# A change to a kernel

A Trainium2 kernel in raw Bass. Each change is traced through the code before it is run; then its result is given, and at the end why.

## The inputs

From the reference program:

~~~python
D_MODEL = 1024
BATCH = 1
SEQ = 512
DEPTH = 1
GRID_W = 64
N_MEM = 256
D_HYENA = 512
HYENA_GROUPS = 8
HYENA_ORDER = 2
SHORT_CONV = 3
FILTER_BANDS = 16
FILTER_EMB = 1 + 2 * FILTER_BANDS
FILTER_FF = 64
DECAY_TARGET = 1e-2
FAST_DECAY_PCT = 0.3
SLOW_DECAY_PCT = 1.5
N_Q_HEADS = 8
N_KV_HEADS = 2
HEAD_DIM = 64
D_ATTN = N_Q_HEADS * HEAD_DIM
D_KV = N_KV_HEADS * HEAD_DIM
Q_BLOCK = 128
ROPE_THETA = 10000.0
D_MIX = D_HYENA + D_ATTN
D_IN = (HYENA_ORDER + 1) * D_HYENA + D_ATTN + 2 * D_KV
MEM_HEADS = 4
MEM_HEAD_DIM = 128
D_MEM_ATTN = MEM_HEADS * MEM_HEAD_DIM
N_GROUPS = 4
EXPERTS_PER_GROUP = 4
N_EXPERTS = N_GROUPS * EXPERTS_PER_GROUP
TOP_K = 2
D_EXPERT = 512
EPS = 1e-6
kernel_name = 'hybrid_hyena_gqa_hmoe_encoder'
~~~

The reference program's inputs, by name, type and shape:

~~~text
x: float32 [1, 512, 1024]
mem: float32 [1, 256, 1024]
norm_mix: float32 [1, 1024]
w_in: float32 [1, 1024, 2304]
hyena_short_w: float32 [1, 3, 1536]
hyena_short_b: float32 [1, 1536]
filt_w1: float32 [1, 33, 64]
filt_b1: float32 [1, 64]
filt_w2: float32 [1, 64, 64]
filt_b2: float32 [1, 64]
filt_w3: float32 [1, 64, 2048]
filt_sin_freq: float32 [1, 2, 64]
hyena_skip: float32 [1, 2, 512]
attn_q_norm: float32 [1, 64]
attn_k_norm: float32 [1, 64]
out_norm_hyena: float32 [1, 512]
out_norm_attn: float32 [1, 512]
w_out: float32 [1, 1024, 1024]
norm_xattn: float32 [1, 1024]
norm_mem: float32 [1, 1024]
w_q_mem: float32 [1, 1024, 512]
w_k_mem: float32 [1, 1024, 512]
w_v_mem: float32 [1, 1024, 512]
mem_q_norm: float32 [1, 128]
mem_k_norm: float32 [1, 128]
w_o_mem: float32 [1, 512, 1024]
norm_moe: float32 [1, 1024]
w_router_grp: float32 [1, 1024, 4]
b_router_grp: float32 [1, 4]
w_router_exp: float32 [1, 1024, 16]
b_router_exp: float32 [1, 16]
w_gate: float32 [1, 16, 1024, 512]
w_up: float32 [1, 16, 1024, 512]
w_down: float32 [1, 16, 512, 1024]
~~~

## The kernel

This version passes the check below. Parts that the changes do not touch are left out, as marked.

~~~python
from contextlib import ExitStack
import numpy as np
import concourse.bass as bass
from concourse import mybir
F32 = mybir.dt.float32
F32R = mybir.dt.float32r
I32 = mybir.dt.int32
ALU = mybir.AluOpType
ACT = mybir.ActivationFunctionType
AX = mybir.AxisListType
P = 128
T, D = 512, 1024
TT, KT = T // P, D // P
NM = 256
MT = NM // P
CH = 512
CT = CH // P
HALF = T // 2
NQ, NKV, HD = 8, 2, 64
MH, MHD = 4, 128
# ... lines 21 to 24 left out
EPS = 1e-6
# ... lines 26 to 37 left out
for _name, _n in (("norm_mix", KT), ("norm_xattn", KT), ("norm_mem", KT), ("norm_moe", KT),
                  ("short_w", 3 * 12), ("short_b", 12), ("skip", 2 * CT), ("hyena_norm", CT),
                  ("attn_norm", CT), ("b1", 1), ("b2", 1), ("freq", 2), ("gmq", 1), ("not_first", 1), ("spare", 1), ("token", TT)):
    COLS[_name] = _at
    _at += _n
NCOLS = _at
ROWS = {}
_at = 0
for _name, _n in (("gq", HD), ("gk", HD), ("gmq", MHD), ("gmk", MHD), ("b_router", NG + NE),
                  ("first4", 4), ("expert", NE), ("extra", 8)):
# ... lines 48 to 59 stand in the diff
    jobs = [("mlp", 0)] + [("memT", j) for j in range(KT // 2)] + [("mlp", 1)]
    def filt(o, tiles):
        return [("filt", o, t, way) for t in tiles for way in range(2)]
    def spec(o, f):
        return [("spec", o, f, c) for c in range(4)]
    jobs += [("hT", 0, k) for k in range(KT)] + [("mk", j) for j in range(MT)] + filt(0, range(4))
# ... lines 66 to 69 left out
    for o in range(2):
        jobs += ([("zT", o, k) for k in range(4)] if o else []) + [("fwd", o, f, c) for f in range(2) for c in range(4)]
        jobs += [("u", c) for c in range(8, 12)] if o == 0 else [(key, i) for key in ("q", "kv") for i in range(TT)]
        jobs += [("inv", o, c) for c in range(CT)]
    jobs += [("kT", 0), ("kT", 1), ("qT", 0), ("qT", 1)]
    n = TT * NQ
    jobs += [("S", s) for s in range(AHEAD)]
    for s in range(-2, n):
        if s >= 0 and s % TT == 1:
            jobs += [("O", s // TT)]
        if s + 2 + AHEAD < n:
            jobs += [("S", s + 2 + AHEAD)]
        if s + 2 < n:
            jobs += [("PT", s + 2)]
        if s in OT_STEPS:
            jobs += [("OT", OT_STEPS.index(s))]
        if s in KT_STEPS:
            jobs += [("kT", 2 + KT_STEPS.index(s))]
        if s in QT_STEPS:
            jobs += [("qT", 2 + QT_STEPS.index(s))]
        if s in HN_STEPS:
            jobs += [("hn", HN_STEPS.index(s))]
        if s in HR_STEPS:
            jobs += [("hr", HR_STEPS.index(s))]
    jobs += [("OT", NQ - 1)]
    jobs += [("yT", k) for k in range(CT)]
# ... lines 96 to 105 left out
    jobs += [("mo", h) for h in range(MH)]
# ... lines 107 to 110 left out
    jobs += [("count",), ("records",), ("gates",)]
    return jobs
def build(nc, a, out, xn_dram, y_dram):
    with ExitStack() as ctx:
        base = nc.sbuf_base + (-nc.sbuf_base) % 64
        used = []
        def at(name, kb, shape, dt=F32):
            return nc.alloc_sbuf_tensor_at(name, shape, dt, offset=base + int(kb * KB))
# ... lines 119 to 160 left out
        q_split = at("q_split", 136, [P, TT, NQ, 2, HD], F32R)
        k_split = at("k_split", 160, [P, TT, NKV, 3, HD], F32R)
        qT = at("qT", 104, [P, NQ, T], F32R)
        kT = at("kT", 88, [P, NKV, 2, T], F32R)
        v_split = at("v_split", 192, [P, TT, NKV, 2, HD], F32R)
        mkT = at("mkT", 168, [P, MH, NM])
        x2 = at("x2", 120, [P, TT, D])
        yT_hi = at("yT_hi", 136, [P, KT, T], F32R)
        yT_lo = at("yT_lo", 64, [P, KT, T], F32R)
        att = at("att", 152, [P, TT, 512])
# ... lines 171 to 174 left out
        inv_wide = at("inv_wide", 176, [P, TT, CT, 2, HD])
# ... lines 176 to 178 left out
        y_sq = at("y_sq", 176, [P, CT, CH])
        xn = at("xn", 136, [P, TT, D])
        mq = at("mq", 152, [P, TT, 512])
        mqT = at("mqT", 160, [P, MH, T])
        mpT = at("mpT", 176, [P, MH, MT, T])
        moT_hi = at("moT_hi", 104, [P, MH, T], F32R)
        moT_lo = at("moT_lo", 112, [P, MH, T], F32R)
# ... lines 186 to 224 left out
        blk = at("blk", 202, [P, P])
        tri = at("tri", 202.5, [P, P])
        small = at("small", 203, [P, 400])
        banks = [ctx.enter_context(nc.psum_tensor(f"bank{b}", [P, 512], F32)) for b in range(8)]
        def sem(name):
            return ctx.enter_context(nc.semaphore(name))
        jobs = psum_jobs()
        number, place, uses = {}, {}, [0] * 8
        turn, first_s = 0, jobs.index(("S", 0))
        tail_s = jobs.index(("yT", 0))
        last_s = max(n for n, j in enumerate(jobs) if j[0] == "PT")
# ... lines 236 to 242 stand in the diff
                number[j] = len(number)
                b = 7
            elif j[0] == "mk":
                number[j] = len(number)
                b = 6 + j[1]
            elif j[:2] == ("hT", 0):
                number[j] = len(number)
                b, turn = j[2] % 6, 0
            elif j[0] == "yT":
                number[j] = len(number)
                b = (6, 7, after[4], after[5])[j[1]]
            elif j[:2] == ("wout", 0):
# ... lines 255 to 257 left out
            else:
                number[j] = len(number)
                span = 6 if first_s <= n <= last_s else 8
# ... lines 261 to 267 left out
        def bank(job):
            return banks[place[job][0]]
        def wait_filled(eng, job):
            eng.wait_ge(filled, number[job] + 1)
        def free(ins, job):
            ins.then_inc(freed[place[job][0]], 1)
        def wait_freed(eng, job):
            eng.wait_ge(freed[place[job][0]], place[job][1] + 1)
# ... lines 276 to 294 left out
        s_z = sem("z_ready")
# ... lines 296 to 299 left out
        s_ms = sem("head_sums_ready")
        s_hrms = sem("head_rms_ready")
# ... lines 302 to 315 left out
        s_ysq = sem("y_square_ready")
# ... lines 317 to 319 left out
        s_att = sem("att_normed")
# ... lines 321 to 340 left out
        dchain, achain, pchain = sem("dve_step"), sem("act_step"), sem("pool_step")
# ... lines 342 to 358 left out
        def count(b, j):
# ... lines 360 to 365 left out
        def row(name):
            lo, hi = ROWS[name]
# ... lines 368 to 405 left out
        splits += [("yT", k) for k in range(CT)] + [("hT", 1, k) for k in range(KT)] + [("mo", h) for h in range(MH)]
# ... lines 407 to 410 left out
        NSEQ = TT * NQ
        def column(s):
            return NQ * (s % TT) + s // TT
        def pair_half(buf, s):
            return buf[:, s // 2 % 2, :, (s % 2) * P:(s % 2 + 1) * P]
        def out_head(h):
            return att[:, :, h * HD:(h + 1) * HD]
# ... lines 418 to 420 left out
        def _(sp_):
# ... lines 422 to 441 left out
            for n, m in ((1, ones), (2, blk), (3, tri)):
# ... lines 443 to 448 left out
            for n in range(NSLOT + 1, len(pieces)):
                load_piece(n)
                if n == last_piece["kv"] + NSLOT:
                    wait_freed(sp_, ("inv", 1, CT - 1))
                    sp_.wait_ge(s_z, 2 * CT)
# ... lines 454 to 460 left out
            wait_freed(sp_, ("mo", MH - 1))
# ... lines 462 to 479 left out
            def expert_load(b, q, c):
                e = sp_.value_load(e_tab[0:1, bass.ds(b, 1)], min_val=0, max_val=NE - 1)
                sp_.wait_ge(s_used, (count(b - 2, 3), count(b - 2, 7), count(b - 1, 11))[c])
# ... lines 483 to 498 left out
        def _(pool):
            steps = [0]
            def link(ins):
                steps[0] += 1
                ins.then_inc(pchain, 1)
                pool.wait_ge(pchain, steps[0])
# ... lines 505 to 513 stand in the diff
                link(pool.tensor_tensor(x3, x3, small[:, 40 + MH * j:44 + MH * j].unsqueeze(2).to_broadcast([P, MH, MHD]), ALU.mult))
                pool.tensor_tensor(x3, x3, row("gmk").unsqueeze(1).to_broadcast([P, MH, MHD]), ALU.mult).then_inc(s_mkn, 1)
            def out_square(h):
                wait_freed(pool, ("OT", h))
                if h >= 2:
                    pool.wait_ge(s_oss, h - 1)
                pool.tensor_tensor(o_sq[:, h % 2], out_head(h), out_head(h), ALU.mult).then_inc(s_osq, 1)
# ... lines 521 to 526 left out
            pool.tensor_copy(inv_wide[:].rearrange("p t c w d -> p (t c w) d"),
                             small[:, 280:312].unsqueeze(2).to_broadcast([P, 8 * TT, HD])).then_inc(s_hwide, 1)
            for h in range(3, NQ):
# ... lines 530 to 541 left out
            def gather(b, q):
                if isinstance(b, int):
                    index = rec_i[:, b:b + 1]
                    if b >= 2:
                        pool.wait_ge(s_t, 2 * b - 2)
                else:
                    index = gather_i[:, q, :]
                    pool.wait_ge(s_t, 2 * b - 2)
                    pool.tensor_copy(index, rec_i[:, bass.ds(b, 1)]).then_inc(s_gi, 1)
                    pool.wait_ge(s_gi, b - 3)
                    pool.sem_inc(waited_pool, 1)
                pool.indirect_dma_start(hg[q][:], None, xn_dram, bass.IndirectOffsetOnAxis(ap=index, axis=0),
# ... lines 554 to 588 left out
        def _(act):
            steps = [0]
            def link(ins):
                steps[0] += 1
                ins.then_inc(achain, 1)
                act.wait_ge(achain, steps[0])
# ... lines 595 to 598 left out
            eps = small[:, 395:396]
            def rms(src, first, n, count):
                for i in range(n):
                    act.activation(fb_flat, src[:, i, :], ACT.Square, accum_out=small[:, first + i:first + i + 1])\
                        .then_inc(s_sq, 1)
                    act.wait_ge(s_sq, count - n + i + 1)
                act.activation(small[:, 16 + first:16 + first + n], small[:, first:first + n], ACT.Sqrt,
                               bias=eps, scale=1.0 / D).then_inc(s_rms, 1)
            act.wait_ge(ld["cols"], 16)
            link(act.activation(eps, col("token"), ACT.Copy, scale=0.0, bias=EPS))
# ... lines 609 to 624 left out
            def head_rms(first, n, width, count, floor=None):
                act.wait_ge(s_ms, count)
                act.activation(small[:, first:first + n], small[:, first:first + n], ACT.Sqrt, bias=eps if floor is None else floor,
                               scale=1.0 / width).then_inc(s_hrms, 1)
            def weight_hi(lo, n):
                for m in range(lo, lo + n):
                    act.wait_ge(ring_ld[ring(m)], 16 * ring_turn(m))
                    if reuses(m):
                        wait_used(act, m - NSLOT)
                    act.activation(w_hi[ring(m)][:], w_raw[ring(m)][:], ACT.Copy).then_inc(s_wh, 1)
            def split_hi(job, dst, scale=1.0):
                wait_filled(act, job)
                act.activation(dst, bank(job)[:], ACT.Copy, scale=scale).then_inc(s_hi, 1)
            def centre_tap(lo):
                for c in range(lo, lo + 4):
                    job = ("u", c)
                    wait_filled(act, job)
                    act.activation(u[:, c, :].rearrange("p (two m) -> p two m", two=2),
                                   bank(job)[:].rearrange("p (m two) -> p two m", two=2), ACT.Identity,
                                   bias=col("short_b", c), scale=col("short_w", 12 + c)).then_inc(s_conv, 1)
            def evac(key, n, dst, scale=None):
                for j in range(n):
# ... lines 647 to 649 left out
                    free(act.activation(out_, bank((key, j))[:, 0:out_.shape[1]], ACT.Copy, scale=by), (key, j))
# ... lines 651 to 662 left out
            for j in range(KT // 2):
                job = ("memT", j)
                wait_filled(act, job)
                for c in range(2):
                    k = 2 * j + c
                    ins = act.activation(memT_hi[:, k, :], bank(job)[:, c * NM:(c + 1) * NM], ACT.Copy, scale=col("norm_mem", k))
                ins.then_inc(s_hi, 1)
            sine(0, a1)
            weight_hi(0, 3)
# ... lines 672 to 677 left out
            weight_hi(3, 1)
# ... lines 679 to 685 left out
            weight_hi(4, 3)
            abs_pair(0, 0)
            abs_pair(0, 1)
            weight_hi(7, 1)
# ... lines 690 to 692 left out
            weight_hi(8, 3)
# ... lines 694 to 698 left out
            weight_hi(11, 1)
            abs_pair(1, 3)
            weight_hi(12, 2)
            centre_tap(0)
            evac_odd(("spec", 1, 0))
            weight_hi(14, 1)
# ... lines 705 to 707 left out
            weight_hi(15, 2)
            act.wait_ge(ld["rows"], 16)
            act.activation(row("gq"), row("gq"), ACT.Copy, scale=HD ** -0.5).then_inc(s_gq, 1)
            weight_hi(17, 1)
            centre_tap(4)
            weight_hi(18, 1)
            evac_odd(("fwd", 0, 0))
            evac_odd(("fwd", 0, 1))
            weight_hi(19, 3)
            centre_tap(8)
            weight_hi(22, 1)
# ... lines 719 to 721 left out
            head_rms(40, MT * MH, MHD, 1)
            weight_hi(23, 3)
            for i in range(TT):
# ... lines 725 to 728 left out
                act.activation(q_sq[:, i, :], bank(job)[:], ACT.Square).then_inc(s_qsq, 1)
                free(act.activation(qkv[:, i, 0:512], bank(job)[:], ACT.Copy), job)
# ... lines 731 to 742 left out
            head_rms(230, TT * NKV, HD, 2)
# ... lines 744 to 746 left out
                ins = act.activation(k_split[:, :, :, w, :], qkv[:, :, 512:640].rearrange("p i (g d) -> p i g d", d=HD), ACT.Copy)
            ins.then_inc(s_khi, 1)
            q_split_hi(3, 5)
            def kT_evac(j):
                wait_filled(act, ("kT", j))
                free(act.activation(kT[:, j // 2, j % 2, :], bank(("kT", j))[:], ACT.Copy), ("kT", j))
# ... lines 753 to 758 stand in the diff
                act.activation(small[:, 280:312], small[:, 280:312], ACT.Sqrt, bias=eps, scale=1.0 / HD).then_inc(s_hroot, 1)
            kT_evac(0)
            kT_evac(1)
            qT_evac(0)
            head_rms(240, TT * NQ, HD, 3)
            act.activation(small[:, 398:399], eps, ACT.Exp)
            qT_evac(1)
            def gqa_exp(s):
                act.wait_ge(s_max, s + 1)
                if s >= NPR:
                    wait_filled(act, ("PT", s - NPR))
                c0 = column(s)
                free(act.activation(pr[:, s % NPR, :], bank(("S", s))[:], ACT.Exp, bias=small[:, 100 + c0:101 + c0],
                                    scale=small[:, 240 + c0:241 + c0],
                                    accum_out=small[:, 140 + c0:141 + c0]), ("S", s))
            def gqa_pt_hi(s):
                wait_filled(act, ("PT", s))
                if s >= NPR:
                    act.wait_ge(s_asq, s // 2 - 1)
                act.activation(pair_half(pT_hi, s), bank(("PT", s))[:].rearrange("p (k n) -> p k n", k=4), ACT.Copy).then_inc(s_phi, 1)
            def out_copy(h):
                act.wait_ge(s_asq, 2 * h + 2)
                if h >= 2:
                    wait_filled(act, ("OT", h - 2))
                free(act.activation(oT[:, h % 2, :], bank(("O", h))[:], ACT.Copy), ("O", h))
            def out_rows(h):
# ... lines 785 to 790 stand in the diff
                gqa_pt_hi(s)
                if s + AHEAD < NSEQ:
                    gqa_exp(s + AHEAD)
                if s % TT == 0 and s > 0:
                    out_copy(s // TT - 1)
                if s - 1 in OT_STEPS:
                    out_rows(OT_STEPS.index(s - 1))
                if s - 1 in KT_STEPS:
# ... lines 799 to 812 stand in the diff
            def tile_norm(first, jobkey, count, i):
                wait_freed(act, (jobkey, 0, i))
                wait_freed(act, (jobkey, 1, i))
                act.activation(fb_flat, x2[:, i, :], ACT.Square, accum_out=small[:, first + i:first + i + 1])\
                    .then_inc(s_sq, 1)
                act.wait_ge(s_sq, count + i + 1)
                act.activation(small[:, 16 + first + i:17 + first + i], small[:, first + i:first + i + 1], ACT.Sqrt,
                               bias=eps, scale=1.0 / D).then_inc(s_rms, 1)
            weight_hi(35, 2)
            for j in range(2):
                wait_filled(act, ("mkT", j))
                free(act.activation(mkT[:, 2 * j:2 * j + 2, :].rearrange("p h m -> p (h m)"), bank(("mkT", j))[:], ACT.Copy),
# ... lines 825 to 829 left out
            weight_hi(37, 2)
            act.wait_ge(s_xn, TT + 2)
            evac("mq", TT, lambda i: mq[:, i, :], 24)
            def mqT_evac(i):
                job = ("mqT", i)
                wait_filled(act, job)
                free(act.activation(mqT[:, :, i * P:(i + 1) * P], bank(job)[:].rearrange("p (h n) -> p h n", h=MH), ACT.Copy,
# ... lines 837 to 843 stand in the diff
            def mem_exp(s):
                i, hp = s // 2, s % 2
                act.wait_ge(s_max, NSEQ + s + 1)
                if s >= NPR:
                    wait_filled(act, ("MPT", s - NPR))
                for c in range(2):
                    ins = act.activation(pr[:, s % NPR, c * NM:(c + 1) * NM], bank(("MS", s))[:, c * NM:(c + 1) * NM], ACT.Exp,
                                         bias=small[:, 180 + 2 * s + c:181 + 2 * s + c],
                                         scale=small[:, 40 + MH * i + 2 * hp + c:41 + MH * i + 2 * hp + c],
                                         accum_out=small[:, 200 + 2 * s + c:201 + 2 * s + c])
                free(ins, ("MS", s))
            def mem_pt(s):
# ... lines 856 to 858 left out
                free(act.activation(mpT[:, 2 * hp:2 * hp + 2, :, i * P:(i + 1) * P],
# ... lines 860 to 866 left out
            weight_hi(39, 3)
            for h in range(MH):
# ... lines 869 to 888 left out
            def hi_part(b, slot_, part, j):
                if not isinstance(b, int) or count(b, j) > NHI:
                    act.wait_ge(s_used, count(b, j) - NHI)
                act.activation(e_hi[buffer(b, j)][:], slot[slot_][:, 1024 * part:1024 * (part + 1)], ACT.Copy).then_inc(s_ehi, 1)
            def hi_parts(b, q, lo, hi):
                for j in range(lo, hi):
                    kind, part = j // 4, j % 4
                    slot_ = 3 * q + kind if kind < 2 else 3 * (1 - q) + 2
                    act.wait_ge(w_ld[slot_], (b - q) * 8 + 16 if kind < 2 else (b + q) * 8)
                    hi_part(b, slot_, part, j)
# ... lines 899 to 907 left out
            def silu(b):
                act.wait_ge(s_used, count(b, 3))
# ... lines 910 to 915 left out
            def out_evac(b, q, used):
                act.wait_ge(s_used, used)
                act.wait_ge(s_meta, b + 1)
                act.activation(eo[q][:, 0:512], banks[5][:], ACT.Copy, scale=meta_g[:, q, :])
                act.activation(eo[q][:, 512:D], banks[6][:], ACT.Copy, scale=meta_g[:, q, :]).then_inc(s_oa, 1)
            def turn(b, q):
# ... lines 922 to 925 left out
                if not isinstance(b, int) or b >= 2:
                    out_evac(b - 2, q, count(b - 1, 11))
# ... lines 928 to 969 left out
        def _(dve):
            steps = [0]
            def link(ins):
                steps[0] += 1
                ins.then_inc(dchain, 1)
                dve.wait_ge(dchain, steps[0])
            def range_reduce(j):
# ... lines 977 to 984 left out
                hi = 6.28125
# ... lines 986 to 990 left out
            def weight_lo(lo, n):
                for m in range(lo, lo + n):
                    dve.wait_ge(s_wh, m + 1)
                    slot_ = ring(m)
                    dve.tensor_tensor(w_lo[slot_][:], w_raw[slot_][:], w_hi[slot_][:].bitcast(F32), ALU.subtract)\
                        .then_inc(s_wl, 1)
            def split_lo(job, dst, hi, scale):
                dve.wait_ge(s_hi, splits.index(job) + 1)
# ... lines 999 to 1002 left out
            for j in range(KT // 2):
                job = ("memT", j)
                dve.wait_ge(s_hi, splits.index(job) + 1)
# ... lines 1006 to 1017 left out
            dve.reciprocal(small[:, 16:18], small[:, 16:18]).then_inc(s_xn, 1)
# ... lines 1019 to 1119 left out
            ins.then_inc(s_ms, 1)
# ... lines 1121 to 1123 left out
            def pointwise(o, f, weights=()):
                if o == 1 and f == 0:
                    wait_filled(dve, ("inv", 0, CT - 1))
# ... lines 1127 to 1157 left out
            def gated(o, c):
                n = CT * o + c
                wait_freed(dve, ("inv", o, c))
                dve.scalar_tensor_tensor(u[:, c, :], u[:, c, :], small[:, 60 + n:61 + n], u[:, CT * (o + 1) + c, :],
                                         ALU.mult, ALU.mult).then_inc(s_z, 1)
            def qk(i):
                return qkv[:, i, 0:640].rearrange("p (h d) -> p h d", d=HD)
            def roped(i, keys_done):
                x3 = qk(i)[:, 0:NQ, :]
                t3 = rope_tmp[:, 0:NQ * HD].rearrange("p (h d) -> p h d", d=HD)
                link(dve.tensor_tensor(x3, x3, row("gq").unsqueeze(1).to_broadcast([P, NQ, HD]), ALU.mult))
                x5 = qkv[:, i, 0:NQ * HD].rearrange("p (h s w d) -> p h s w d", s=2, w=2, d=HD // 4)
                t5 = rope_tmp[:, 0:NQ * HD].rearrange("p (h s w d) -> p h s w d", s=2, w=2, d=HD // 4)
                sn = rope[:, 1, i, :].rearrange("p (s w d) -> p s w d", s=2, w=2)
                for w in range(2):
                    for s in range(2):
                        ins = dve.tensor_tensor(t5[:, :, s, w, :], x5[:, :, s, 1 - w, :],
                                                sn[:, s, w, :].unsqueeze(1).to_broadcast([P, NQ, HD // 4]), ALU.mult)
                link(ins)
                link(dve.tensor_tensor(x3, x3, rope[:, 0, i, :].unsqueeze(1).to_broadcast([P, NQ, HD]), ALU.mult))
# ... lines 1178 to 1180 left out
            weight_lo(19, 1)
            pointwise(0, 1)
            weight_lo(20, 2)
            outer_taps(8)
            for c in range(CT):
# ... lines 1186 to 1188 left out
            weight_lo(22, 1)
            pointwise(1, 0)
            weight_lo(23, 1)
# ... lines 1192 to 1195 left out
            weight_lo(25, 1)
            dve.wait_ge(s_ms, 1)
            def keys_roped():
                x4 = qkv[:, :, NQ * HD:(NQ + NKV) * HD].rearrange("p i (h d) -> p i h d", d=HD)
                x6 = qkv[:, :, NQ * HD:(NQ + NKV) * HD].rearrange("p i (h s w d) -> p i h s w d", s=2, w=2, d=HD // 4)
# ... lines 1201 to 1205 left out
                link(dve.tensor_tensor(x4, x4, inv.unsqueeze(3).to_broadcast([P, TT, NKV, HD]), ALU.mult))
                link(dve.tensor_tensor(x4, x4, row("gk").unsqueeze(1).unsqueeze(1).to_broadcast([P, TT, NKV, HD]), ALU.mult))
                for w in range(2):
                    for s in range(2):
                        ins = dve.tensor_tensor(t6[:, :, :, s, w, :], x6[:, :, :, s, 1 - w, :],
                                                sn[:, :, s, w, :].unsqueeze(2).to_broadcast([P, TT, NKV, HD // 4]), ALU.mult)
                link(ins)
                link(dve.tensor_tensor(x4, x4, cs.unsqueeze(2).to_broadcast([P, TT, NKV, HD]), ALU.mult))
# ... lines 1214 to 1221 left out
            keys = qkv[:, :, NQ * HD:(NQ + NKV) * HD].rearrange("p i (h d) -> p i h d", d=HD)
            sq = rope_tmp[:, 0:512].rearrange("p (i h d) -> p i h d", i=TT, d=HD)
            link(dve.tensor_tensor(sq, keys, keys, ALU.mult))
            dve.tensor_reduce(small[:, 230:238], rope_tmp[:, 0:512].rearrange("p (h d) -> p h d", d=HD), AX.X, ALU.add)\
                .then_inc(s_ms, 1)
            dve.wait_ge(s_ms, 2)
# ... lines 1228 to 1234 left out
            dve.wait_ge(s_hrms, 2)
            link(dve.reciprocal(small[:, 230:238], small[:, 230:238]))
# ... lines 1237 to 1244 left out
            dve.tensor_reduce(small[:, 240:272], q_sq[:].rearrange("p i (h d) -> p (i h) d", d=HD), AX.X, ALU.add).then_inc(s_ms, 1)
            for c in range(CT):
                skipped(1, c)
            dve.wait_ge(s_hrms, 3)
            dve.reciprocal(small[:, 240:272], small[:, 240:272]).then_inc(s_qinv, 1)
            def hyena_inverse():
                dve.wait_ge(s_hroot, 1)
                dve.reciprocal(small[:, 280:312], small[:, 280:312]).then_inc(s_hrec, 1)
            def hyena_norm(c):
                job = ("hr", c)
                wait_filled(dve, job)
                free(dve.scalar_tensor_tensor(u[:, c, :], u[:, c, :], col("hyena_norm", c), bank(job)[:], ALU.mult, ALU.mult), job)
                wait_freed(dve, job)
                in_time = u[:, c, :].rearrange("p (two m) -> p m two", two=2)
                def pairs(ap):
                    return ap.rearrange("p (m two) -> p m two", two=2)
                link(dve.tensor_copy(pairs(yT_hi[:, c, :]), in_time))
                dve.tensor_tensor(pairs(yT_lo[:, c, :]), in_time, pairs(yT_hi[:, c, :].bitcast(F32)), ALU.subtract)\
                    .then_inc(s_yh, 1)
# ... lines 1264 to 1270 stand in the diff
                top = small[:, 100 + c0:101 + c0]
                link(dve.tensor_reduce(top, bank(("S", s))[:], AX.X, ALU.max, negate=True))
                dve.tensor_tensor(top, top, small[:, 240 + c0:241 + c0], ALU.mult).then_inc(s_max, 1)
            def gqa_lo(s):
                job = ("PT", s)
                dve.wait_ge(s_phi, s + 1)
                free(dve.tensor_tensor(pair_half(pT_lo, s), bank(job)[:].rearrange("p (k n) -> p k n", k=4),
                                       pair_half(pT_hi, s).bitcast(F32), ALU.subtract), job)
# ... lines 1279 to 1284 stand in the diff
            dve.wait_ge(s_hrms, 1)
            dve.reciprocal(small[:, 40:48], small[:, 40:48]).then_inc(s_minv, 1)
            dve.wait_ge(s_vhi, 1)
            dve.tensor_tensor(v_split[:, :, :, 1, :], qkv[:, :, 640:768].rearrange("p i (g d) -> p i g d", d=HD),
                              v_split[:, :, :, 0, :].bitcast(F32), ALU.subtract).then_inc(s_vlo, 1)
            for s in range(NSEQ):
                if s + AHEAD + 1 < NSEQ:
                    gqa_max(s + AHEAD + 1)
                gqa_lo(s)
                if GATED_STEP <= s < GATED_STEP + CT:
# ... lines 1295 to 1322 stand in the diff
                    wait_filled(dve, job)
                    xs = x2[:, i, h * 512:(h + 1) * 512]
                    free(dve.tensor_tensor(xs, xs, bank(job)[:], ALU.add), job)
            dve.wait_ge(ld["x2"], 16 * TT)
            for k in range(CT):
                split_lo(("yT", k), yT_lo[:, CT + k, :], yT_hi[:, CT + k, :], col("attn_norm", k))
            weight_lo(29, 3)
            residual("wout", 0)
            weight_lo(32, 4)
            residual("wout", 1)
            weight_lo(36, 1)
# ... lines 1334 to 1336 left out
            dve.reciprocal(small[:, 24:28], small[:, 24:28]).then_inc(s_xn, 1)
            weight_lo(37, 2)
            for i in range(TT):
                wait_freed(dve, ("mq", i))
                ins = head_sums(mq[:, i, :].rearrange("p (h d) -> p h d", d=MHD),
                                att_sq[:].rearrange("p (h d) -> p h d", d=MHD), small[:, 40 + MH * i:44 + MH * i])
# ... lines 1343 to 1349 stand in the diff
            def mem_max(s):
                wait_filled(dve, ("MS", s))
                c0 = 40 + MH * (s // 2) + 2 * (s % 2)
                top = small[:, 180 + 2 * s:182 + 2 * s]
                link(dve.tensor_reduce(top, bank(("MS", s))[:].rearrange("p (h m) -> p h m", h=2), AX.X, ALU.max, negate=True))
                dve.tensor_tensor(top, top, small[:, c0:c0 + 2], ALU.mult).then_inc(s_max, 1)
            def mem_probs(s):
# ... lines 1357 to 1359 left out
                link(dve.reciprocal(small[:, 224:226], small[:, 200 + 2 * s:202 + 2 * s]))
# ... lines 1361 to 1370 left out
            weight_lo(39, 3)
            for h in range(MH):
                split_lo(("mo", h), moT_lo[:, h, :], moT_hi[:, h, :], 1.0)
            def R(lo, n):
                return rt[:, lo:lo + n]
            def R3(lo, w, n=TT):
                return rt[:, lo:lo + n * w].rearrange("p (t w) -> p t w", w=w)
            def bc(x, w):
                return x.unsqueeze(2).to_broadcast([P, TT, w])
            def tile_residual(i, h):
# ... lines 1381 to 1383 left out
                free(dve.tensor_tensor(xs, xs, bank(job)[:], ALU.add), job)
            def x2T_lo(i, halves=range(2)):
                for h in halves:
                    job = ("x2T", i, h)
                    dve.wait_ge(s_hi, splits.index(job) + 1)
                    at_ = (slice(None), slice(4 * h, 4 * h + 4), slice(i * P, (i + 1) * P))
                    free(dve.tensor_tensor(hT_lo[at_], bank(job)[:].rearrange("p (k n) -> p k n", k=4), hT_hi[at_].bitcast(F32),
                                           ALU.subtract), job)
            def tile_xn(i):
                dve.wait_ge(s_rms, 2 + TT + i + 1)
                link(dve.reciprocal(small[:, 28 + i:29 + i], small[:, 28 + i:29 + i]))
# ... lines 1395 to 1397 left out
            def tile_logits(i):
# ... lines 1399 to 1402 left out
                free(dve.scalar_tensor_tensor(lg[:, i, :], bank(job)[:, 0:20], r, part_, ALU.mult, ALU.add), job)
# ... lines 1404 to 1406 left out
            link(dve.tensor_tensor(scaled, wr[:], cols[:, c0:c0 + KT].unsqueeze(2).to_broadcast([P, KT, NG + NE]), ALU.mult))
# ... lines 1408 to 1412 left out
            dve.tensor_tensor(less[:], iota[:, 0:NE].unsqueeze(1).to_broadcast([P, NE, NE]),
                              iota[:, 0:NE].unsqueeze(2).to_broadcast([P, NE, NE]), ALU.is_lt)
# ... lines 1415 to 1449 left out
            first4 = row("first4").unsqueeze(1).to_broadcast([P, TT, 4])
            def first_only(dst, x, top, scratch, scratch1):
                link(dve.tensor_tensor(dst, x, bc(top, 4), ALU.is_equal))
# ... lines 1453 to 1475 left out
            for t in range(TT):
                dve.tensor_tensor(E12[:, t], ohg[:, t, :].unsqueeze(2).to_broadcast([P, NG, EPG]),
                                  both4[:, t, :].unsqueeze(1).to_broadcast([P, NG, EPG]), ALU.mult).then_inc(s_oh, 1)
# ... lines 1479 to 1508 left out
            hi, xsel, places, blocks = R(780, 8), R(800, 8), R(820, 8), R(840, 8)
# ... lines 1510 to 1566 left out
            def lo_part(b, slot_, part, j):
                dve.wait_ge(s_ehi, count(b, j))
# ... lines 1569 to 1586 left out
            def act_mul(b):
                dve.wait_ge(s_silu, b + 1)
                dve.wait_ge(s_used, count(b, 7))
# ... lines 1590 to 1592 left out
            def actT_lo(b, hi=gaT_hi, dst=gaT_lo):
                dve.wait_ge(s_ahi, b + 1)
                dve.tensor_tensor(dst[:], banks[4][:], hi[:].bitcast(F32), ALU.subtract).then_inc(s_alo, 1)
# ... lines 1596 to 1634 left out
        def _(pe):
# ... lines 1636 to 1670 left out
            def chunk_jobs(name, act_hi, act_lo, weights_first=False, width=512, part=slice(None), split=None, filler=None):
                for n in range(first_piece[name], last_piece[name] + 1)[part]:
                    _, k0, nk, _, jobs_ = pieces[n]
                    if filler and n == filler[0]:
                        constant_products(filler[1], filler[2])
                    pe.wait_ge(s_wl, n + 1)
                    wh, wl = piece_view(w_hi, n), piece_view(w_lo, n)
                    for j, job in enumerate(jobs_):
                        if k0 == 0:
                            open_bank(pe, job)
                        tile_ = slice(j * P, (j + 1) * P)
                        for kk in range(nk):
                            k = k0 + kk
                            if split and j == 0:
                                wait_freed(pe, split(k))
                            final = n == last_piece[name] and kk == nk - 1
                            for m, (act_, w_) in enumerate(((act_hi, wh), (act_hi, wl), (act_lo, wh))):
                                if weights_first:
                                    left, right = w_[:, kk, tile_], act_[:, k, :]
                                else:
                                    left, right = act_[:, k, tile_], w_[:, kk, :]
                                ins = pe.matmul(bank(job)[:, 0:width], left, right, start=(k == 0 and m == 0),
                                                stop=(final and m == 2))
                            if final:
                                done(ins)
                    if not final:
                        ins.then_inc(ring_used, 1)
# ... lines 1698 to 1703 left out
            def l1_job(o):
# ... lines 1705 to 1709 left out
                for c in range(CT):
# ... lines 1711 to 1723 left out
            def z_jobs(o):
                for k in range(4):
                    if k == 0:
                        if o == 0:
                            for c in range(CT):
                                wait_freed(pe, ("u", c))
                        else:
                            constant_products(("zT", 1, 0), 7)
                            pe.wait_ge(s_z, CT)
                    transposes(("zT", o, k), [u[:, c, k * P:(k + 1) * P] for c in range(CT)])
# ... lines 1734 to 1739 left out
            chunk_jobs("mk", memT_hi, memT_lo, part=slice(0, 3), split=lambda k: ("memT", k // 2))
            hT_jobs(0, x_in, lambda k: pe.wait_ge(s_xn, TT))
            chunk_jobs("mk", memT_hi, memT_lo, part=slice(3, 4), split=lambda k: ("memT", k // 2))
# ... lines 1743 to 1745 left out
            chunk_jobs("mv", memT_hi, memT_lo)
# ... lines 1747 to 1753 left out
            chunk_jobs("v", hT_hi, hT_lo, weights_first=True)
# ... lines 1755 to 1758 left out
            chunk_jobs("g1", hT_hi, hT_lo, weights_first=True)
            l1_job(1)
            def fwd_jobs(o):
                for f in range(2):
                    for c in range(4):
# ... lines 1764 to 1773 left out
                        for k in range(2):
                            hi, lo = (d[:, k, c, f * P:(f + 1) * P] for d in (dft_hi, dft_lo))
                            z_h, z_l = zt_hi[:, 2 * par + k, :], zt_lo[:, 2 * par + k, :]
                            pairs += [(hi, z_h), (lo, z_h), (hi, z_l)]
                        done(accumulate(job, bank(job)[:], pairs))
            def inv_jobs(o):
# ... lines 1780 to 1784 left out
                for c in range(CT):
# ... lines 1786 to 1793 left out
            chunk_jobs("g2", hT_hi, hT_lo, weights_first=True)
# ... lines 1795 to 1797 left out
            chunk_jobs("q", hT_hi, hT_lo)
            chunk_jobs("kv", hT_hi, hT_lo, width=256)
# ... lines 1800 to 1806 left out
            kT_job(0)
            kT_job(1)
            pe.wait_ge(s_qlo, TT)
            for h in range(2):
                qT_job(h)
            def hyena_sums(n):
# ... lines 1813 to 1820 stand in the diff
                    pe.wait_ge(s_hwide, 1)
                transposes(("hr", c), [inv_wide[:, t, c].rearrange("p w d -> p (w d)") for t in range(TT)])
            def score(s):
                i, h = s % TT, s // TT
                job = ("S", s)
                open_bank(pe, job)
                if i == 0:
                    wait_freed(pe, ("qT", h))
                if s in (0, NSEQ // 2):
                    for part in range(2):
                        wait_freed(pe, ("kT", 2 * (h // 4) + part))
                done(accumulate(job, bank(job)[:], [(qT[:, h, i * P:(i + 1) * P], kT[:, h // 4, part, :]) for part in range(2)]))
            def pt(s):
                if s < len(FILL):
                    constant_products(("PT", s), FILL[s])
                wait_freed(pe, ("S", s))
                transposes(("PT", s), [pr[:, s % NPR, k * P:(k + 1) * P] for k in range(4)])
            def pv(j):
# ... lines 1839 to 1844 left out
                for s in (2 * j, 2 * j + 1):
                    wait_freed(pe, ("PT", s))
# ... lines 1847 to 1852 left out
            def out_T(h):
                job = ("OT", h)
# ... lines 1855 to 1861 left out
            def output_tile(n, j):
                _, k0, nk, _, jobs_ = pieces[n]
                pe.wait_ge(s_wl, n + 1)
                pe.wait_ge(s_yh, k0 + nk)
                wh, wl = piece_view(w_hi, n), piece_view(w_lo, n)
                job = jobs_[j]
                if k0 == 0:
                    open_bank(pe, job)
                tile_ = slice(j * P, (j + 1) * P)
                for kk in range(nk):
                    k = k0 + kk
                    pe.matmul(bank(job)[:], yT_hi[:, k, tile_], wh[:, kk, :], start=(k == 0), stop=False)
                    pe.matmul(bank(job)[:], yT_hi[:, k, tile_], wl[:, kk, :], start=False, stop=False)
                    ins = pe.matmul(bank(job)[:], yT_lo[:, k, tile_], wh[:, kk, :], start=False, stop=False)
                if j == TT - 1:
                    ins.then_inc(ring_used, 1)
            wo0 = first_piece["wo0"]
            for s in range(AHEAD):
                score(s)
            for s in range(-2, NSEQ):
                if s + 2 + AHEAD < NSEQ:
                    score(s + 2 + AHEAD)
                if s + 2 < NSEQ:
                    pt(s + 2)
                if s in OT_STEPS:
                    out_T(OT_STEPS.index(s))
                if s in KT_STEPS:
                    kT_job(2 + KT_STEPS.index(s))
                if s in QT_STEPS:
                    qT_job(2 + QT_STEPS.index(s))
                if s in HN_STEPS:
                    hyena_sums(HN_STEPS.index(s))
                if s in HR_STEPS:
                    hyena_inverse_T(HR_STEPS.index(s))
                for m in range(2 * (s - NSEQ) + 6, 2 * (s - NSEQ) + 8):
                    if m >= 0:
# ... lines 1898 to 1910 stand in the diff
                transposes(("mkT", j), [mk[:, m, h * MHD:(h + 1) * MHD] for h in (2 * j, 2 * j + 1) for m in range(MT)])
            hT_jobs(1, x2, residual_done("wout"))
            chunk_jobs("wq", hT_hi, hT_lo, split=lambda k: ("hT", 1, k))
            for i in range(TT):
                wait_freed(pe, ("mq", i))
                transposes(("mqT", i), [mq[:, i, h * MHD:(h + 1) * MHD] for h in range(MH)])
# ... lines 1917 to 1940 left out
            for h in range(MH):
                job = ("mo", h)
                open_bank(pe, job)
                done(accumulate(job, bank(job)[:], [(mv[:, k, h * MHD:(h + 1) * MHD], mpT[:, h, k, :]) for k in range(MT)]))
            def wom_tile(i, h):
# ... lines 1946 to 1948 left out
                for n in (n0, n0 + 1):
                    pe.wait_ge(s_wl, n + 1)
                    wh, wl = piece_view(w_hi, n), piece_view(w_lo, n)
                    for kk in range(2):
# ... lines 1953 to 1955 left out
                        tile_ = slice(i * P, (i + 1) * P)
                        pe.matmul(bank(job)[:], moT_hi[:, k, tile_], wh[:, kk, :], start=(k == 0), stop=False)
                        pe.matmul(bank(job)[:], moT_hi[:, k, tile_], wl[:, kk, :], start=False, stop=False)
                        ins = pe.matmul(bank(job)[:], moT_lo[:, k, tile_], wh[:, kk, :], start=False, stop=(k == MH - 1))
# ... lines 1960 to 1964 left out
            def router_half(i, h):
# ... lines 1966 to 1968 left out
                tile_ = slice(i * P, (i + 1) * P)
# ... lines 1970 to 1977 left out
            def keep_clock(dst, n):
                for _ in range(n):
                    pe.matmul(dst, ones_r[:], ones_r[:].unsqueeze(1).to_broadcast([P, 4, P]), start=True, stop=True)
# ... lines 1981 to 1998 left out
            job = ("count",)
# ... lines 2000 to 2036 left out
            def gate_up(b, q):
# ... lines 2038 to 2047 left out
                for j in range(8):
# ... lines 2049 to 2052 left out
                    kind, part = j // 4, j % 4
                    pe.wait_ge(s_elo, count(b, j))
# ... lines 2055 to 2070 left out
            def down(b, q, turn_, parts=range(4)):
# ... lines 2072 to 2074 left out
                for k in parts:
                    pe.wait_ge(s_elo, count(turn_, 8 + k))
# ... lines 2077 to 2104 left out
            for half in range(2):
                for k in range(4):
                    pe.wait_ge(s_elo, count(nb, k))
# ... lines 2108 to 2196 left out
~~~

## The check

Each version is built for the chip and then run in the instruction-level simulator with its race detector on. The run must end, and the outputs must be finite and agree with the reference within bounds. A version can fail by a data race, a semaphore race, a deadlock, NaN or inf, wrong values, a read of memory that it has not written, or a refusal by the build. The simulator fills memory that was never written with NaN and refuses most reads of bytes that still belong to an earlier tile. The race detector takes semaphore waits and drains, with what follows from them, as order. Queue order serves between TensorE's matmuls and transposes, except in the row-tile case below; on another engine it does not order a compute instruction's write after an earlier compute instruction's read, whatever the distance. It also counts as data races, when nothing orders them, two engines on one PSUM bank and 32-partition quadrant, reads included; two matmuls from different row tiles of one tiling mode into one bank and quadrant; and two Pool instructions in which different Q7 cores both read or both write the same 16 partitions, the cores being counted from each operand's start partition. A wait on an engine's compute instruction covers its earlier compute instructions. Most reads of SBUF or PSUM bytes last written under another tensor's name are refused, padding included.

## Change 1, to the kernel above

~~~diff
--- before.py
+++ after.py
@@ -48,12 +48,14 @@
     ROWS[_name] = (_at, _at + _n)
     _at += _n
 NROWS = _at
-HR_STEPS = [20, 21, 23, 24]
+HR_STEPS = [16, 20, 24, 28]
 GATED_STEP = 1
-HN_STEPS = [7, 11, 12, 15]
+HN_STEPS = [8, 12]
 MK_STEP = 9
-QT_STEPS = [1, 3, 9, 13, 17, 19]
-KT_STEPS = [5, 8]
+QT_STEPS = [1, 5, 9, 11, 13, 15]
+KT_STEPS = [3, 7]
+EARLY = NQ - 2
+EARLY_STEP = TT * EARLY + 5
 OT_STEPS = [TT * h + 6 for h in range(NQ - 1)]
 FILL = [3, 3, 2, 2] + [1] * 6
 def psum_jobs():
@@ -236,7 +238,7 @@
         for n, j in enumerate(jobs):
             if j[0] == "O":
                 b = 6
-            elif first_s < n < tail_s and j[0] not in ("S", "PT"):
+            elif first_s < n < tail_s and j[0] in ("OT", "hn", "hr"):
                 number[j] = len(number)
                 b = 7
             elif j[0] == "gates":
@@ -505,9 +507,6 @@
             pool.memset(a2[FF:P, 0:1], 0.0).then_inc(s_w3, 1)
             pool.wait_ge(s_qinv, 1)
             pool.tensor_tensor(ident_pair[:], ident[:, 0:HD], ident[:, HD:P], ALU.add).then_inc(s_pair, 1)
-            for c in range(CT):
-                pool.wait_ge(s_z, CT + c + 1)
-                pool.tensor_tensor(y_sq[:, c, :], u[:, c, :], u[:, c, :], ALU.mult).then_inc(s_ysq, 1)
             def mk_normed(j):
                 pool.wait_ge(s_minv, 1)
                 x3 = mk[:, j, :].rearrange("p (h d) -> p h d", d=MHD)
@@ -753,6 +752,9 @@
             def qT_evac(h):
                 wait_filled(act, ("qT", h))
                 free(act.activation(qT[:, h, :], bank(("qT", h))[:], ACT.Copy), ("qT", h))
+            def y_square(c):
+                act.wait_ge(s_z, CT + c + 1)
+                act.activation(y_sq[:, c, :], u[:, c, :], ACT.Square).then_inc(s_ysq, 1)
             def hyena_root():
                 for n in range(len(HN_STEPS)):
                     wait_freed(act, ("hn", n))
@@ -785,6 +787,10 @@
                 job = ("OT", h)
                 wait_filled(act, job)
                 free(act.activation(out_head(h), bank(job)[:, 0:TT * HD].rearrange("p (i d) -> p i d", i=TT), ACT.Copy), job)
+            def out_root(lo, hi, count):
+                top = small[:, 340:340 + TT * NQ].rearrange("p (i h) -> p i h", h=NQ)[:, :, lo:hi]
+                act.wait_ge(s_ms, count)
+                act.activation(top, top, ACT.Sqrt, scale=1.0 / HD).then_inc(s_hrms, 1)
             for s in range(AHEAD):
                 gqa_exp(s)
             for s in range(NSEQ):
@@ -799,14 +805,18 @@
                     kT_evac(2 + KT_STEPS.index(s - 1))
                 if s - 1 in QT_STEPS:
                     qT_evac(2 + QT_STEPS.index(s - 1))
-                if s == HN_STEPS[-1] + 2:
+                if GATED_STEP < s <= GATED_STEP + CT:
+                    y_square(s - GATED_STEP - 1)
+                if s == HN_STEPS[-1] + 1:
                     hyena_root()
-                if s in (11, 14, 17):
-                    weight_hi(26 + (s - 11) // 3, 1)
-            act.activation(small[:, 398:399], eps, ACT.Sqrt)
+                if s in (8, 10, 19):
+                    weight_hi(26 + (8, 10, 19).index(s), 1)
+                if s == EARLY_STEP:
+                    act.activation(small[:, 398:399], eps, ACT.Sqrt)
+                    out_root(0, EARLY, 4)
             out_copy(NQ - 1)
             out_rows(NQ - 1)
-            head_rms(340, TT * NQ, HD, 4, floor=0.0)
+            out_root(EARLY, NQ, 5)
             for k in range(CT):
                 split_hi(("yT", k), yT_hi[:, CT + k, :], col("attn_norm", k))
             weight_hi(29, 6)
@@ -837,7 +847,7 @@
                                     scale=col("gmq")), job)
             for i in range(TT - 1):
                 mqT_evac(i)
-            head_rms(40, TT * MH, MHD, 5)
+            head_rms(40, TT * MH, MHD, 6)
             act.activation(small[:, 398:399], eps, ACT.Exp)
             mqT_evac(TT - 1)
             act.wait_ge(s_mqn, 1)
@@ -1264,7 +1274,7 @@
             def hyena_sums(n):
                 job = ("hn", n)
                 wait_filled(dve, job)
-                free(dve.tensor_copy(small[:, 280 + 8 * n:288 + 8 * n], bank(job)[:, 0:8]), job)
+                free(dve.tensor_copy(small[:, 280 + 16 * n:296 + 16 * n], bank(job)[:, 0:16]), job)
             def gqa_max(s):
                 wait_filled(dve, ("S", s))
                 c0 = column(s)
@@ -1279,6 +1289,22 @@
             def out_sums(h):
                 dve.wait_ge(s_osq, h + 1)
                 return dve.tensor_reduce(small[:, 340:372].rearrange("p (i h) -> p i h", h=NQ)[:, :, h], o_sq[:, h % 2], AX.X, ALU.add)
+            def heads(base, lo, hi):
+                return small[:, base:base + TT * NQ].rearrange("p (i h) -> p i h", h=NQ)[:, :, lo:hi]
+            def out_roots(lo, hi):
+                bottom, top = heads(140, lo, hi), heads(340, lo, hi)
+                for k in range(TT * lo, TT * hi):
+                    wait_freed(dve, ("S", k))
+                link(dve.tensor_tensor(bottom, bottom, bottom, ALU.mult))
+                dve.scalar_tensor_tensor(top, bottom, EPS * HD, top, ALU.mult, ALU.add).then_inc(s_ms, 1)
+            def out_normed(lo, hi, roots):
+                top = heads(340, lo, hi)
+                dve.wait_ge(s_hrms, roots)
+                link(dve.reciprocal(top, top))
+                for h in range(lo, hi, 2):
+                    o4 = att[:, :, h * HD:(h + 2) * HD].rearrange("p i (h d) -> p i h d", d=HD)
+                    dve.tensor_tensor(o4, o4, heads(340, h, h + 2).unsqueeze(3).to_broadcast([P, TT, 2, HD]), ALU.mult)\
+                        .then_inc(s_att, 1)
             dve.wait_ge(s_qinv, 1)
             for s in range(AHEAD + 1):
                 gqa_max(s)
@@ -1295,28 +1321,23 @@
                     gated(1, s - GATED_STEP)
                 if s - 1 in HN_STEPS:
                     hyena_sums(HN_STEPS.index(s - 1))
-                if s == HN_STEPS[-1] + 3:
+                if s == HN_STEPS[-1] + 1:
                     hyena_inverse()
-                if s in (12, 15, 19):
-                    weight_lo(26 + (12, 15, 19).index(s), 1)
+                if s in (10, 12, 22):
+                    weight_lo(26 + (10, 12, 22).index(s), 1)
                 if s - 3 in OT_STEPS:
                     out_sums(OT_STEPS.index(s - 3)).then_inc(s_oss, 1)
-                if s - 2 in HR_STEPS:
-                    hyena_norm(HR_STEPS.index(s - 2))
-            for k in range(NSEQ):
-                wait_freed(dve, ("S", k))
-            link(dve.tensor_tensor(small[:, 140:172], small[:, 140:172], small[:, 140:172], ALU.mult))
+                if s - 1 in HR_STEPS:
+                    hyena_norm(HR_STEPS.index(s - 1))
+                if s == EARLY_STEP:
+                    out_roots(0, EARLY)
+                if s == EARLY_STEP + 1:
+                    out_normed(0, EARLY, 4)
             for h in (NQ - 2, NQ - 1):
                 ins = out_sums(h)
             link(ins)
-            dve.scalar_tensor_tensor(small[:, 340:372], small[:, 140:172], EPS * HD, small[:, 340:372], ALU.mult, ALU.add)\
-                .then_inc(s_ms, 1)
-            dve.wait_ge(s_hrms, 4)
-            link(dve.reciprocal(small[:, 340:372], small[:, 340:372]))
-            for i in range(TT):
-                o3 = att[:, i, :].rearrange("p (h d) -> p h d", d=HD)
-                dve.tensor_tensor(o3, o3, small[:, 340 + NQ * i:340 + NQ * (i + 1)].unsqueeze(2).to_broadcast([P, NQ, HD]),
-                                  ALU.mult).then_inc(s_att, 1)
+            out_roots(EARLY, NQ)
+            out_normed(EARLY, NQ, 5)
             def residual(jobkey, h):
                 for i in range(TT):
                     job = (jobkey, h, i)
@@ -1343,7 +1364,7 @@
                 if i < TT - 1:
                     link(ins)
             ins.then_inc(s_ms, 1)
-            dve.wait_ge(s_hrms, 5)
+            dve.wait_ge(s_hrms, 6)
             link(dve.reciprocal(small[:, 40:56], small[:, 40:56]))
             link(dve.tensor_scalar(small[:, 40:56], small[:, 40:56], MHD ** -0.5, None, ALU.mult))
             dve.tensor_copy(small[0:1, 397:398], small[0:1, 40:41]).then_inc(s_mqn, 1)
@@ -1813,8 +1834,9 @@
                 job = ("hn", n)
                 open_bank(pe, job)
                 pe.wait_ge(s_ysq, CT)
-                for c in range(CT):
-                    ins = pe.matmul(bank(job)[:, 2 * c:2 * c + 2], y_sq[:, c, n * P:(n + 1) * P], blk[:, 0::HD], start=True, stop=True)
+                for m in range(2 * CT):
+                    t, c = divmod(2 * CT * n + m, CT)
+                    ins = pe.matmul(bank(job)[:, 2 * m:2 * m + 2], y_sq[:, c, t * P:(t + 1) * P], blk[:, 0::HD], start=True, stop=True)
                 done(ins)
             def hyena_inverse_T(c):
                 if c == 0:
@@ -1898,13 +1920,17 @@
                         output_tile(wo0 + m // TT, m % TT)
                 if s >= 0 and s % 2 == 1:
                     pv(s // 2)
-            for j in range(2, TT):
-                output_tile(wo0 + 1, j)
+            output_tile(wo0 + 1, 2)
             out_T(NQ - 1)
-            pe.wait_ge(s_att, TT)
-            for k in range(CT):
+            output_tile(wo0 + 1, 3)
+            def yT_job(k):
+                pe.wait_ge(s_att, k + 1)
                 transposes(("yT", k), [att[:, i, k * P:(k + 1) * P] for i in range(TT)])
-            chunk_jobs("wo0", yT_hi, yT_lo, part=slice(2, None), split=lambda k: ("yT", k - CT))
+            for k in range(CT - 1):
+                yT_job(k)
+            chunk_jobs("wo0", yT_hi, yT_lo, part=slice(2, 3), split=lambda k: ("yT", k - CT))
+            yT_job(CT - 1)
+            chunk_jobs("wo0", yT_hi, yT_lo, part=slice(3, 4), split=lambda k: ("yT", k - CT))
             chunk_jobs("wo1", yT_hi, yT_lo)
             pe.wait_ge(s_mkn, MT)
             for j in range(2):
~~~

### Trace

**Step 1. The diff, hunk by hunk.**
- Schedules: `HR_STEPS` 16,20,24,28; `HN_STEPS` 8,12; new `QT_STEPS`, `KT_STEPS`; `EARLY` = 6, `EARLY_STEP` = 4*6+5 = 29.
- Bank choice: only OT, hn and hr stay in bank 7; later kT/qT jobs join S/PT in banks 0–5.
- Pool loses the y_sq loop and its `s_z` waits; ACT gains `y_square`.
- ACT gains `out_root` (s_ms 4 and 5); weight_hi 26–28 move to steps 8, 10, 19; the memory `head_rms` waits 6.
- DVE: `hyena_sums` copies 16 columns; `out_roots`/`out_normed` split over heads 0–5 and 6–7; weight_lo 26–28 at 10, 12, 22; memory waits s_hrms 6.
- PE: hn does 8 matmuls; the tail is reordered with `yT_job`, and wo0 parts 2 and 3 are separated.

**Step 2. Bank rotation: can PE block for ever?** kT/qT fall at steps 1,3,5,7,9,11,13,15. With six banks, an allocation reuses the sixth one back.
- S at odd step p: back over PT, S, qT, PT, S to PT(p-1), freed by `gqa_lo(p-1)` on DVE. That needs ACT `gqa_pt_hi(p-1)` and S(p+AHEAD), issued at PE steps p-3 and p-2.
- PT at step p lands on S(p+AHEAD), freed by ACT's exp in its step p, which precedes `out_copy` there. It needs `gqa_max(p+AHEAD)`, which is DVE step p-1.
- qT at step p lands on PT(p), freed by `gqa_lo(p)`; its inputs were issued by PE step p-1.

Each wait points backwards. The expression that places wout and the `after` list are in left-out lines, so no statement is made about them.

**Step 3. Does a score wait for a qT not yet issued?** `score(4h)` runs at PE step 4h-2-AHEAD, before that step's qT. The unchanged qT(2) at step 1 already requires 6-AHEAD > 1, so AHEAD ≤ 4. At AHEAD = 4: qT(3), step 5, is needed at 6; qT(4), step 9, at 10; qT(5), 11 against 14; qT(6), 13 against 18; qT(7), 15 against 22. kT 2 and 3 at steps 3 and 7 precede score(16) at 10. ACT evacuates at the following step: for qT(3), ACT step 6 needs PT(6) and S(10), both issued at PE step 4.

The `filled` numbering follows S, PT, OT, kT, qT, hn, hr in the list and on PE alike.

**Step 4. y_sq on ACT.** `gated(1, c)` runs at DVE steps 1–4; `y_square(c)` at ACT steps 2–5 waits `s_z` ≥ CT+c+1, so u[c] is finished. PE's hn at step 8 waits `s_ysq` = 4, reached at ACT step 5. y_sq covers 176–184 KiB, the same bytes as inv_wide (8 KiB). Could Pool's inv_wide overtake PE's reads of y_sq? hn filled → `hyena_sums` → freed → `hyena_root` → `s_hroot` → `hyena_inverse` → `s_hrec`. Pool's wait before the copy is in left-out lines and the diff does not touch them. Later `hyena_norm` writes u; ACT's read of u precedes it through s_ysq, PE and `filled`.

Removed waits: Pool no longer waits on s_z. `mk_normed` still waits `s_minv`, a DVE increment later than the head sums that read mk. `out_square` still waits for OT freed, an ACT instruction after y_square. Earlier users of 176–184 outside the printed lines cannot be traced; DVE's s_z comes after its s_qinv, so the new writer inherits the ordering that s_qinv gave.

**Step 5. hn values.** For n=0, m=0..7 gives t=0,1 and c=0..3; for n=1, t=2,3. Column 280+16n+2m+w equals 280+8t+2c+w, the former layout. Each matmul has `start=True` and nothing accumulates: as the Trainium skill's PSUM page states, clearing bits leaves data intact. The 16-column copy reads only written columns, and 2*16 columns fill 280–311.

**Step 6. Hyena timing.** DVE step 13 does `hyena_sums(1)`, then `hyena_inverse`, waiting for ACT's `hyena_root` at step 13. ACT gets there with `gqa_exp(13+AHEAD)`, whose maximum was taken at DVE step 12. No cycle. PE step 16 waits `s_hwide`. The printed order puts inv_wide before out_square(3..). If out_square(2) comes first, it needs OT(2), PE step 14, freed at ACT step 15, and s_oss 1 from DVE step 9; both precede PE step 16.

yT_hi at 136 KiB covers q_split. The first `hyena_norm`, DVE step 17, waits for hr(0), issued on PE after qT(7) at step 15, and TensorE matmuls complete in program order; the reads of q_split are over.

**Step 7. Early denominators.** At DVE step 29: `out_sums(5)` (29-3=26), then `hyena_norm(3)`, then `out_roots(0, 6)`. Is the head-5 sum complete when read? The `link` on `bottom*bottom` waits on dchain, which covers the earlier reduce. The waits on S 0..23 cover accum_out columns 8i+h for h ≤ 5, matching `column(s)`. s_ms becomes 4 and ACT step 29 waits 4; its gqa_pt_hi(29) precedes that wait, so `gqa_lo(29)` can proceed. `out_root` passes no bias where 0.0 stood; other printed activations do the same.

At DVE step 30, s_hrms 4 admits `out_normed(0, 6)`. OT(5) was copied at ACT step 27, before the increment. Pool's reads of att heads 0–5 ended with s_osq 6. ACT's out_rows(6) and Pool's out_square(6) touch columns 384–447, while DVE writes 0–383. Increments: s_att 3.

Tail: sums 6 and 7, `link`, waits on S 24..31, s_ms 5, s_hrms 5, s_att 4. Memory then uses 6 and 6. The operands [P,4,2,64] match the broadcast.

**Step 8. The PE tail and weights.** yT k reads heads 2k and 2k+1 and waits s_att k+1, which is exactly that pair. Could part 2 need a weight prepared only after yT(3)? The last pieces, 39–41, end at 41; wo0, wo1, wq and wom have four pieces each by their k ranges, so wo0 is 26–29. Part 2 is piece 28, ready at ACT 19 and DVE 22. Piece 29 is prepared after the yT splits, and PE reaches it only after `yT_job(3)`. Part 2 (k=4,5) needs yT 0 and 1 split; DVE performs these after out_normed(6, 8), which depends on OT(7), already issued. Part 3 (k=6,7) needs yT 2 and 3.

`output_tile(wo0+1, 3)` after out_T still increments ring_used after piece 26. It needs s_yh 4, reached at DVE step 29. Numbers: OT(7), yT 0–3, then wout, whose `done` comes only in piece 29.

Weight 26 at ACT step 8: SP's extra gate on s_z 8 comes only after the load of piece 28, so it cannot stall the earlier splitting.

**Step 9. Weighing.** No fault is found in the printed lines. The riskiest new accesses are the early multiplication of att and the shared rotation of kT/qT. The first is closed by `dve.wait_ge(s_hrms, roots)` with the s_osq waits, the second by the backward-pointing bank waits of step 2. Residual doubt lies in the hidden placement of `after` and earlier users of 176–184 KiB. The forecast is a pass.

Verdict before the run: it passes the check (chance of passing: 83 in 100).

### Result

The version passed the check.

## Why change 1 passed

A near version failed with a data race:

~~~text
RaceCondition: Single-core race (core 0)
WRITE(yT_hi_108) without proper synchronization with prior op READ(q_split_101) which is PE instruction #1244, but this WRITE is only synchronized with PE instructions through #1237.
Prior Instruction I-5247 :  PE Matmult wait:S[bank1_freed]>=24 out=[dt.float32@bank1_set:[[512, 128], [1, 128]]] in=[dt.float32@ident_180_set:[[128, 128], [1, 128]], dt.float32@q_split_101_set+896:[[4096, 128], [1, 128]]] start_tensor_calc=True stop_tensor_calc=True is_transpose=True tile_size=(128, 128) tile_position=(0, 0) 
[cut]
~~~

From that version to this one:

~~~diff
--- before.py
+++ after.py
@@ -53,5 +53,5 @@
 HN_STEPS = [8, 12]
 MK_STEP = 9
-QT_STEPS = [1, 5, 9, 13, 17, 21]
+QT_STEPS = [1, 5, 9, 11, 13, 15]
 KT_STEPS = [3, 7]
 EARLY = NQ - 2
~~~

The tightest place is `yT_hi` at 136 KiB lying over `q_split`, also at 136 KiB. DVE's `hyena_norm(c)` writes `yT_hi[:, c, :]`; PE's qT transposes read `q_split`. The norm's printed order behind PE is `wait_filled(dve, ("hr", c))`, and DVE's other waits on PE reach no further than S, PT and hn jobs already issued. The norm of chunk c is therefore ordered only after the qT jobs issued before hr(c).

With `HR_STEPS = [16, 20, 24, 28]`, hr(0) is issued at PE step 16. `QT_STEPS = [1, 5, 9, 11, 13, 15]` puts the last qT at step 15, so the `filled` count for hr(0) covers every read of `q_split`; a wait on an engine's compute instruction covers its earlier compute instructions, by the check's rule.

The near version had `[1, 5, 9, 13, 17, 21]`: qT(6) and qT(7) came at steps 17 and 21, after hr(0), and qT(7) also came after hr(1) at step 20. Its message reports this: a `yT_hi_108` write against a PE transpose reading `q_split_101`, PE #1244, with the write synchronized only through #1237. The read's offset, `q_split_101_set+896`, is 7*2*64 elements: head 7 of tile 0, hence qT(7). Those bytes lie in `yT_hi[:, 1, :]` (elements 512 to 1023), so the write is that of `hyena_norm(1)`, which waits for hr(1). The first norm writes only over heads 0 to 3 of tile 0, and qT(6) at step 17 still precedes hr(1). The shared bytes are real, so on a chip that schedule could likely overwrite unread queries (not run).

The trace in hindsight. Step 6 decided it: "hr(0), issued on PE after qT(7) at step 15". Step 8's count of four pieces each is an inference, since the piece list is left out, but the printed lines agree with it: `weight_hi(39, 3)` ends at 41, and `wom_tile` takes two pieces for each half. Its placement of wo0 at 26–29 agrees with `weight_lo(29, 3)` before `residual("wout", 0)`. Steps 2, 4 and 8 rest partly on left-out lines: `after`, Pool's wait before `inv_wide`, earlier users of 176 KiB. The pass settles those doubts for the simulator.

To carry over. When steps of an interleaved schedule move, check each pair of buffers that share bytes: where the overwriting engine waits only for another compute job on the last reader's engine, as here, that reader, itself a compute instruction, must be issued before that job.
